# A change to a kernel

A Trainium2 kernel in raw Bass. Each change is traced through the code before it is run; then its result is given, and at the end why.

## The inputs

From the reference program:

~~~python
D_MODEL = 1024
BATCH = 1
SEQ = 256
DEPTH = 2
ATTN_HEAD_DIM = 64
ATTN_HEADS = D_MODEL // 256
ATTN_V_DIM = 2 * ATTN_HEAD_DIM
ATTN_QK_WIDTH = ATTN_HEADS * 2 * ATTN_HEAD_DIM
ATTN_V_WIDTH = ATTN_HEADS * ATTN_V_DIM
Q_BLOCK = 128
ROPE_THETA = 10000.0
SSM_GROUP_CH = 16
SSM_GROUPS = D_MODEL // 32
SSM_WIDTH = SSM_GROUPS * SSM_GROUP_CH
SSM_STATE = 64
SSM_DT_MIN = 1e-3
SSM_DT_MAX = 1e-1
N_BRANCHES = 2
OFF_K = ATTN_QK_WIDTH
OFF_V = OFF_K + ATTN_QK_WIDTH
OFF_U = OFF_V + ATTN_V_WIDTH
OFF_G = OFF_U + SSM_WIDTH
IN_WIDTH = OFF_G + N_BRANCHES * D_MODEL
D_FF = 256 * ((8 * D_MODEL // 3 + 255) // 256)
N_EXPERTS = 8
TOP_K = 2
MOE_BLOCK = 256
RMS_EPS = 1e-6
kernel_name = "hybrid_diffattn_s5_moe_encoder"
_drawn_inputs = setup_inputs
def setup_inputs(seed: int = 0) -> dict:
    key = jax.random.key(seed)
    ks = iter(jax.random.split(key, 40))
    f32 = jnp.float32
    n_dense = (DEPTH + 1) // 2
    n_moe = DEPTH // 2
    def nrm(shape, scale):
        return jax.random.normal(next(ks), shape, f32) * scale
    def gain(shape):
        return 1.0 + nrm(shape, 0.02)
    ssm_p = (DEPTH, 2, SSM_GROUPS, SSM_STATE)
    n_idx = jnp.arange(SSM_STATE, dtype=f32)
    return {
        "x": nrm((BATCH, SEQ, D_MODEL), 1.0),
        "norm_mix": gain((DEPTH, D_MODEL)),
        "w_in": nrm((DEPTH, D_MODEL, IN_WIDTH), D_MODEL ** -0.5),
        "attn_lambda": nrm((DEPTH, 4, ATTN_HEAD_DIM), 0.1),
        "attn_subln": gain((DEPTH, ATTN_V_DIM)),
        "ssm_lam_re": -0.5 + nrm(ssm_p, 0.01),
        "ssm_lam_im": math.pi * n_idx + nrm(ssm_p, 0.01),
        "ssm_log_dt": jax.random.uniform(next(ks), (DEPTH, 2, SSM_GROUPS), f32,
                                         math.log(SSM_DT_MIN), math.log(SSM_DT_MAX)),
        "ssm_b_re": nrm((DEPTH, 2, SSM_GROUPS, SSM_STATE, SSM_GROUP_CH), (2 * SSM_GROUP_CH) ** -0.5),
        "ssm_b_im": nrm((DEPTH, 2, SSM_GROUPS, SSM_STATE, SSM_GROUP_CH), (2 * SSM_GROUP_CH) ** -0.5),
        "ssm_c_re": nrm((DEPTH, 2, SSM_GROUPS, SSM_GROUP_CH, SSM_STATE), (2 * SSM_STATE) ** -0.5),
        "ssm_c_im": nrm((DEPTH, 2, SSM_GROUPS, SSM_GROUP_CH, SSM_STATE), (2 * SSM_STATE) ** -0.5),
        "ssm_d": nrm((DEPTH, SSM_WIDTH), 1.0),
        "w_glu": nrm((DEPTH, SSM_WIDTH, SSM_WIDTH), SSM_WIDTH ** -0.5),
        "w_branch": nrm((DEPTH, N_BRANCHES, ATTN_V_WIDTH, D_MODEL), ATTN_V_WIDTH ** -0.5),
        "w_out": nrm((DEPTH, D_MODEL, D_MODEL), D_MODEL ** -0.5),
        "norm_ffn": gain((DEPTH, D_MODEL)),
        "ffn_w1": nrm((n_dense, D_MODEL, D_FF), D_MODEL ** -0.5),
        "ffn_w3": nrm((n_dense, D_MODEL, D_FF), D_MODEL ** -0.5),
        "ffn_w2": nrm((n_dense, D_FF, D_MODEL), D_FF ** -0.5),
        "moe_router": nrm((n_moe, D_MODEL, N_EXPERTS), D_MODEL ** -0.5),
        "moe_w1": nrm((n_moe, N_EXPERTS, D_MODEL, D_FF), D_MODEL ** -0.5),
        "moe_w3": nrm((n_moe, N_EXPERTS, D_MODEL, D_FF), D_MODEL ** -0.5),
        "moe_w2": nrm((n_moe, N_EXPERTS, D_FF, D_MODEL), D_FF ** -0.5),
        "norm_final": gain((D_MODEL,)),
    }
def setup_inputs(seed=0):
    import zlib
    import numpy as np
    out = dict(_drawn_inputs(seed))
    spreads = {}
    factors = {}
    for name, (base, spread) in spreads.items():
        noise = np.random.default_rng([zlib.crc32(name.encode()), seed]).standard_normal(out[name].shape)
        drawn = base * np.exp(spread * noise) if base else spread * noise
        out[name] = __import__('jax').numpy.asarray(drawn.astype(out[name].dtype))
    for name, factor in factors.items():
        out[name] = (out[name] * factor).astype(out[name].dtype)
    return out
~~~

## The kernel

This version passes the check below. Parts that the changes do not touch are left out, as marked.

~~~python
import math
import concourse.bass as bass
from concourse import mybir
from contextlib import ExitStack
P = 128
SEQ, D = 256, 1024
TH = SEQ // P
KD = D // P
HEADS, HD = 4, 64
WA = HEADS * 2 * HD
NGATE = 2
IN_WIDTH = 4 * WA + NGATE * D
# ... lines 13 to 15 left out
PAIRS, GC, NS = 16, 16, 64
EPS = 1e-6
TW = 2048
RAWS, SPLITS = 11, 3
FC = 256
NCH = D_FF // FC
MIX_TILES, FFN_TILES = 25, 3 * NCH
T_FFN0 = MIX_TILES
T_MIX1 = T_FFN0 + FFN_TILES
T_MOE = T_MIX1 + MIX_TILES
T_MIX = (0, T_MIX1)
C_ID, C_TRI, C_ONE, C_IOTA, C_MASK, C_PAT, C_COS, C_SIN = 0, 128, 256, 384, 512, 640, 672, 800
C_END = 928
W_IN_ORDER = [3, 0, 1, 2, 4, 5, 6, 7]
def mixer_turns():
    names = ["par"]
    for l in range(2):
        names += [(l, "x", g) for g in range(4)] + [(l, "ct", g) for g in range(4)]
        names += [(l, "u", g) for g in range(2)] + [(l, "q", t) for t in range(2)] + [(l, "k", t) for t in range(2)]
        names += [(l, "b", g) for g in range(8)] + [(l, "cb", 0)]
        for s in range(9):
            if s < 8:
                names += [(l, "sc0", s), (l, "sc1", s)]
            if s > 0:
                names.append((l, "o", s - 1))
        names += [(l, "a", t) for t in range(2)] + [(l, "s", t) for t in range(2)] + [(l, "s2", t) for t in range(2)]
        names += [(l, "m", g) for g in range(4)] + [(l, "h", g) for g in range(4)]
    names += ["router", "pos"]
# ... lines 44 to 50 stand in the diff
PJ_PER_LAYER = 15
class Order:
    def __init__(self, eng, sem):
        self.eng, self.sem, self.n, self.turn, self.per = eng, sem, 0, None, 0
    def step(self, ins):
        ins.then_inc(self.sem, 1)
        self.n += 1
        self.eng.wait_ge(self.sem, self.n if self.turn is None else self.turn * self.per + self.n)
    def loop(self, turn, per):
        self.turn, self.per, self.start = turn, per, self.n
    def end(self, trips=None):
        assert self.n - self.start == self.per, (self.n - self.start, self.per)
        self.turn = None
        if trips is not None:
            self.n = self.start + trips * self.per
def build(nc, x, norm_mix, w_in, attn_lambda, attn_subln, ssm_lam_re, ssm_lam_im, ssm_log_dt, ssm_b_re, ssm_b_im,
          ssm_c_re, ssm_c_im, ssm_d, w_glu, w_branch, w_out, norm_ffn, ffn_w1, ffn_w3, ffn_w2, moe_router,
          moe_w1, moe_w3, moe_w2, norm_final, consts, out):
    f32, f32r, i32, u32 = mybir.dt.float32, mybir.dt.float32r, mybir.dt.int32, mybir.dt.uint32
    ACT, ALU, AX = mybir.ActivationFunctionType, mybir.AluOpType, mybir.AxisListType
    MUL, ADD, SUB = ALU.mult, ALU.add, ALU.subtract
    ctx = ExitStack()
    with ctx:
        def sb(name, shape, dt=f32):
            return ctx.enter_context(nc.sbuf_tensor(name, shape, dt))
        def sem(name):
            return ctx.enter_context(nc.semaphore(name))
# ... lines 78 to 80 left out
        at_hi = sb("at_hi", [P, KD, SEQ], f32r)
        at_lo = sb("at_lo", [P, KD, SEQ], f32r)
        ht_hi = sb("ht_hi", [P, 2, SEQ], f32r)
        ht_lo = sb("ht_lo", [P, 2, SEQ], f32r)
# ... lines 85 to 88 left out
        ureg = sb("ureg", [P, TH, WA])
# ... lines 90 to 104 left out
        cblk = area(4096, 4096).rearrange("p (k r d q g h) -> p k r d q g h", k=2, r=2, d=2, q=PAIRS, g=2)
        ut2 = area(8192, 1024).rearrange("p (b c) -> p b c", b=8)
        cbm = area(9216, 256).rearrange("p (b c) -> p b c", b=8)
# ... lines 108 to 123 left out
        craw = [area(c0, 1024).rearrange("p (i a s) -> p i a s", i=8, a=2) for c0 in (8192, TMP + 4096)]
        bpre = gflat.rearrange("p (d r b q t g h) -> p d r b q t g h", d=2, r=2, b=8, q=2, t=2, g=2)
        banks = [ctx.enter_context(nc.psum_tensor(f"bank{i}", [P, 512], f32)) for i in range(8)]
        PJ, PY, PV, TR = banks[0:2], banks[2:4], banks[4:6], banks[6:8]
# ... lines 128 to 136 left out
        tr_free = [sem("tr_free0"), sem("tr_free1")]
        at_hi_ready, at_lo_ready = sem("at_hi_ready"), sem("at_lo_ready")
# ... lines 139 to 147 left out
        zs_ready, zs_used, states_ready, y_done = sem("zs_ready"), sem("zs_used"), sem("states_ready"), sem("y_done")
        max_ready, exp_ready, w_ready, wt_tr, wt_ready = sem("max_ready"), sem("exp_ready"), sem("w_ready"), sem("wt_tr"), sem("wt_ready")
        o_ready, avar_ready, aroot_ready, a_ready = sem("o_ready"), sem("avar_ready"), sem("aroot_ready"), sem("a_ready")
        s_ready, tg_ready, s2_ready, gate_ready, m_ready, x_added = (sem("s_ready"), sem("tg_ready"), sem("s2_ready"),
# ... lines 152 to 172 left out
                return "ab"[j], 0, 0
            c, i = (j - 2) // 3, (j - 2) % 3
            g = c if i == 2 else c + 1
            return "abc"[i], g % NCH, g // NCH
        def moe_full_value(j, turn):
            s = moe_slot(j)
            base = raw_uses(s, T_MOE) if s < 3 else 0
            first = min(i for i in range(FFN_TILES) if moe_slot(i) == s)
            return turn * (32 * FFN_TILES // RAWS) + 32 * (base + (j - first) // RAWS + 1)
        SS, VAR, RT, RI, MX, NB, RS, RR, C1 = 0, 2, 4, 6, 8, 10, 12, 14, 16
        AS, AV, AR, AI, LSUM, LEXP, NLAM = 24, 32, 40, 48, 56, 60, 64
        def col(i, n=1):
            return small[:, i:i + n]
        def row(i, n=1):
            return gflat[0:64, i * P:(i + n) * P]
        lamv = gflat[:, 4 * P:8 * P].rearrange("p (l a b c) -> p l a b c", l=2, a=2, b=2)
        lamp = gflat[:, 26 * P:28 * P].rearrange("p (j c) -> p j c", c=HD)
        R_LR, R_LI, R_DT, R_EDT, R_lr, R_li, R_k, R_red, R_er, R_sn, R_sh, R_t, R_u, R_den, R_am = (
            0, 1, 2, 3, 8, 9, 10, 11, 12, 13, 14, 15, 23, 24, 25)
        PACK = 16
        A_RE, A_IM, CO_RE, CO_IM, COS, SIN, RAD2 = range(7)
        kflat = qk[:, 1, :, :].rearrange("p t c -> p (t c)")
        probs = kflat[:, 0:512].rearrange("p (a k) -> p a k", a=2)
        wdiff = kflat[:, 512:768]
        wdiff_t = kflat[:, 768:1024].rearrange("p (t q) -> p t q", t=2)
        u_rows = ureg[:, :, :].rearrange("p t c -> p (t c)").rearrange("p (q t c) -> p q t c", q=PAIRS, t=TH)
# ... lines 199 to 205 stand in the diff
        free_at, seen = {}, [0, 0]
        for name, n in TURN.items():
            if name != "par" and name[1:] in AT_ORDER:
                free_at[name] = (at_lo_ready, name[0] * AT_PER_LAYER + AT_ORDER[name[1:]] + 1)
            else:
                seen[n % 2] += 1
                free_at[name] = (tr_free[n % 2], seen[n % 2])
        NAME = {n: name for name, n in TURN.items()}
        def at_count(l, kind, g):
            return l * AT_PER_LAYER + AT_ORDER[(kind, g)] + 1
        def wait_read(eng, name):
            s, v = free_at[name]
            eng.wait_ge(s, v)
        def wait_turn(eng, name):
            eng.wait_ge(tr_full, TURN[name] + 1)
            return TR[TURN[name] % 2]
        def use(l, i):
            return PJ_PER_LAYER * l + i
        def pj_read(l, i):
            return (PJ_PER_LAYER - 2) * l + i + 1
        def piece(start, size):
            return gflat[:, start:start + size]
        cols = piece(256, 48).rearrange("p (a t e) -> p a t e", a=2, t=2)
        column = small[:, 72:76].rearrange("p (a t) -> p a t", a=2)
        r_logit = piece(320, 16).rearrange("p (t e) -> p t e", t=2)
        r_best = piece(336, 16).rearrange("p (t e) -> p t e", t=2)
# ... lines 232 to 256 left out
        def _(sp):
# ... lines 258 to 262 left out
            def split_k(slot, w, k0, c0, n):
                kk = TW // n
                dst = raw[:, slot, :].rearrange("p (k c) -> p k c", c=n)
                src = w[k0 * P:(k0 + kk) * P, c0:c0 + n].rearrange("(k p) c -> p k c", p=P)
# ... lines 267 to 351 left out
        def _(pe):
            def mm(o, a, b, start, stop):
                return pe.matmul(o, a, b, start=start, stop=stop)
            def three(o, a_hi, a_lo, b_hi, b_lo, start, stop):
                mm(o, a_hi, b_hi, start, False)
                mm(o, a_hi, b_lo, False, False)
                return mm(o, a_lo, b_hi, False, stop)
            def open_turn(name):
                n = TURN[name]
# ... lines 361 to 363 left out
            def transposes(name, sources):
                bank = open_turn(name)
                for i, src in enumerate(sources):
                    rows = src.shape[0]
                    last = pe.transpose(bank[:, i * rows:(i + 1) * rows], src, ident[0:rows, 0:rows])
                last.then_inc(tr_full, 1)
            def proj(t, l, i, k0, first, last):
                pe.wait_ge(lo_ready, t + 1)
                s = t % SPLITS
                for th in range(TH):
                    if first and i == PJ_PER_LAYER - 1:
                        pe.wait_ge(x_added, 8 * l + th + 1)
                    elif first and i > 0:
                        pe.wait_ge(pj_free[th], pj_read(l, i - 1))
                    for k in range(4):
                        m = three(PJ[th][:, :], at_hi[:, k0 + k, th * P:(th + 1) * P], at_lo[:, k0 + k, th * P:(th + 1) * P],
                                  hi[:, s, k * 512:(k + 1) * 512], lo[:, s, k * 512:(k + 1) * 512],
                                  first and k == 0, last and k == 3)
                    if last and th == 0:
                        m.then_inc(pj0_full, 1)
                m.then_inc(tile_used, 1)
            def heads_of(region, th):
                return [region[:, th, h * P:(h + 1) * P] for h in range(HEADS)]
            def s5_in(l, q):
                if 16 * l + q >= 2:
                    pe.wait_ge(pv_free, 16 * l + q - 1)
                b, r0 = q // 2, (q % 2) * 64
                v = PV[q % 2][:, :].rearrange("p (r d c) -> p r d c", r=2, d=2)
                for d in range(2):
                    for r in range(2):
                        rhs = ut2[r0:r0 + 64, b, :] if d == 0 else ut2[r0:r0 + 64, b, ::-1]
                        m = mm(v[:, r, d, :], bbt[r0:r0 + 64, d, r, b, :], rhs, True, True)
                m.then_inc(pv_full, 1)
# ... lines 397 to 416 stand in the diff
                for c in range(2):
                    bank = open_turn((l, f"sc{c}", j))
                    mm(bank[:, 0:SEQ], q_t[c * HD:(c + 1) * HD, h, th * P:(th + 1) * P],
                       k_t[c * HD:(c + 1) * HD, h, :], True, True).then_inc(tr_full, 1)
            def head_out(l, j):
                h = j // 2
                pe.wait_ge(w_ready, 8 * l + j + 1)
                bank = open_turn((l, "o", j))
                for i in range(2):
                    m = pe.transpose(bank[:, i * P:(i + 1) * P], wdiff[:, i * P:(i + 1) * P], ident)
                m.then_inc(wt_tr, 1)
                pe.wait_ge(wt_ready, 8 * l + j + 1)
                for i in range(2):
                    m = mm(bank[:, 2 * P:3 * P], wdiff_t[:, i, :], vreg[:, i, h * P:(h + 1) * P], i == 0, i == 1)
                m.then_inc(tr_full, 1)
            def mixer(l):
                t = T_MIX[l]
                for g in range(4):
                    pe.wait_ge(xn_ready, 4 * l + g // 2 + 1)
                    transposes((l, "x", g), [xn[:, g // 2, (4 * (g % 2) + i) * P:(4 * (g % 2) + i + 1) * P] for i in range(4)])
                pe.wait_ge(bc_in, BC_LOADS * (l + 1))
                for g in range(4):
                    transposes((l, "ct", g), [craw[g // 2][:, 4 * (g % 2) + i, :, :].rearrange("p a s -> p (a s)") for i in range(4)])
                pe.wait_ge(at_lo_ready, at_count(l, "x", 3))
                proj(t, l, 0, 0, True, False)
                proj(t + 1, l, 0, 4, False, True)
                proj(t + 2, l, 1, 0, True, False)
                proj(t + 3, l, 1, 4, False, True)
                pe.wait_ge(pj_free[1], pj_read(l, 0))
                for g in range(2):
                    transposes((l, "u", g), [u_flat[:, (4 * g + i) * P:(4 * g + i + 1) * P] for i in range(4)])
# ... lines 448 to 450 left out
                for th in range(TH):
                    transposes((l, "q", th), heads_of(qk[:, 0, :, :], th))
# ... lines 453 to 455 left out
                for th in range(TH):
                    transposes((l, "k", th), heads_of(qk[:, 1, :, :], th))
# ... lines 458 to 462 left out
                for q in range(PAIRS):
                    b, q2 = q // 2, q % 2
                    for d in range(2):
                        r0 = q2 * 64 + d * 32
                        for r in range(2):
                            m = mm(bank[r0:r0 + 32, b * 32:(b + 1) * 32],
                                   bpre[:, d, r, b, q2, 1 - d, :, :].rearrange("p g h -> p (g h)"),
                                   cblk[:, 0, r, d, q, :, :].rearrange("p g h -> p (g h)"), r == 0, r == 1)
                m.then_inc(tr_full, 1)
                wait_read(pe, (l, "b", 6))
                wait_read(pe, (l, "b", 7))
                wait_read(pe, (l, "u", 0))
                wait_read(pe, (l, "u", 1))
                wait_read(pe, (l, "k", 0))
                wait_read(pe, (l, "k", 1))
                wait_read(pe, (l, "q", 1))
                for s in range(8):
                    s5_in(l, 2 * s)
                    s5_in(l, 2 * s + 1)
                    scores(l, s)
                    proj(t + 8 + s, l, 4 + s // 2, 4 * (s % 2), s % 2 == 0, s % 2 == 1)
                    if s == 0:
                        wait_read(pe, (l, "cb", 0))
                        pe.wait_ge(pj_free[1], pj_read(l, 3))
                    if s > 0:
                        head_out(l, s - 1)
                        s5_out(l, 2 * s - 2)
                        s5_out(l, 2 * s - 1)
                head_out(l, 7)
                s5_out(l, 14)
                s5_out(l, 15)
                pe.wait_ge(a_ready, 2 * l + 2)
                for th in range(TH):
                    transposes((l, "a", th), heads_of(areg, th))
                pe.wait_ge(at_lo_ready, at_count(l, "a", 1))
                proj(t + 16, l, 8, 0, True, True)
# ... lines 499 to 508 stand in the diff
                proj(t + 19, l, 11, 4, True, True)
                proj(t + 20, l, 12, 4, True, True)
                pe.wait_ge(m_ready, 4 * l + 4)
                for g in range(4):
                    transposes((l, "m", g), [gates[:, g // 2, 0, (4 * (g % 2) + i) * P:(4 * (g % 2) + i + 1) * P] for i in range(4)])
                pe.wait_ge(at_lo_ready, at_count(l, "m", 3))
                for n in range(2):
                    proj(t + 21 + 2 * n, l, 13 + n, 0, True, False)
                    proj(t + 22 + 2 * n, l, 13 + n, 4, False, True)
                for g in range(4):
                    pe.wait_ge(xn_ready, 4 * l + 2 + g // 2 + 1)
                    transposes((l, "h", g), [xn[:, g // 2, (4 * (g % 2) + i) * P:(4 * (g % 2) + i + 1) * P] for i in range(4)])
                pe.wait_ge(at_lo_ready, at_count(l, "h", 3))
            pe.wait_ge(loads, 32)
            pe.wait_ge(dve_par, 1)
            transposes("par", [row(PACK + i) for i in range(7)])
            mixer(0)
            def up2(c, a_tile, a_slot, b_tile, b_slot):
                pe.wait_ge(lo_ready, a_tile + 1)
                if c is not None:
                    pe.wait_ge(h_done, c)
                for th in range(TH):
                    for k in range(4):
                        m = three(PJ[th][:, :], at_hi[:, k, th * P:(th + 1) * P], at_lo[:, k, th * P:(th + 1) * P],
                                  hi[:, a_slot, k * 512:(k + 1) * 512], lo[:, a_slot, k * 512:(k + 1) * 512], k == 0, False)
                m.then_inc(tile_used, 1)
# ... lines 535 to 537 left out
                for th in range(TH):
                    for k in range(4):
                        m = three(PJ[th][:, :], at_hi[:, 4 + k, th * P:(th + 1) * P], at_lo[:, 4 + k, th * P:(th + 1) * P],
# ... lines 541 to 544 left out
            def hidden_t2(done):
                pe.wait_ge(h_done, done)
                for th in range(TH):
                    for f in range(2):
                        m = pe.transpose(TR[0][:, f * SEQ + th * P:f * SEQ + (th + 1) * P],
# ... lines 550 to 573 left out
            for th in range(TH):
                for k in range(KD):
                    for i, a in enumerate((at_hi, at_lo)):
                        m = mm(bank[:, th * 8:(th + 1) * 8], a[:, k, th * P:(th + 1) * P].bitcast(f32), router[:, k, :],
# ... lines 578 to 582 left out
            mm(bank[:, 0:8], tri, sel[:, 0, :], True, True)
            mm(bank[:, 8:16], tri, sel[:, 1, :], True, False)
            mm(bank[:, 8:16], ones, sel[:, 0, :], False, True)
            mm(bank[:, 16:24], ones, sel[:, 0, :], True, False)
            mm(bank[:, 16:24], ones, sel[:, 1, :], False, True).then_inc(tr_full, 1)
            def gather():
                for k in range(KD):
                    for th in range(TH):
                        m = mm(banks[4 + k // 4][:, (k % 4) * P:(k % 4 + 1) * P], xn[:, th, k * P:(k + 1) * P],
                               place[:, th, :], th == 0, th == 1)
                m.then_inc(xe_full, 1)
            def up(b, c, half):
                j = 3 * c - 1 + half if c > 0 else half
                s = (T_MOE + j) % SPLITS
                pe.wait_ge(lo_ready, b * FFN_TILES + (T_MOE + j + 1))
                if half == 0 and c == NCH - 1:
                    pe.wait_ge(gt_ready, b + 1)
                if half == 0 and c == NCH:
                    pe.wait_ge(xe_lo_ready, b + 2)
                for k in range(4):
                    m = three(h_bank(c)[:, :], at_hi[:, 4 * half + k, 0:P], at_lo[:, 4 * half + k, 0:P],
                              hi[:, s, k * 512:(k + 1) * 512], lo[:, s, k * 512:(k + 1) * 512],
                              half == 0 and k == 0, half == 1 and k == 3)
# ... lines 606 to 626 left out
            def combine(b):
                pe.wait_ge(gt_ready, b + 1)
                pe.wait_ge(ye_ready, b + 1)
                for i, bank in enumerate(comb_banks):
                    th, n = i // 2, i % 2
                    mm(bank[:, :], ht_hi[:, th, P:2 * P], at_hi[:, 4 * n:4 * n + 4, P:2 * P], True, False)
                    mm(bank[:, :], ht_hi[:, th, P:2 * P], at_lo[:, 4 * n:4 * n + 4, P:2 * P], False, True).then_inc(comb_full, 1)
            def expert_step(b, c, final=False):
# ... lines 635 to 641 left out
                if c == 3:
                    for th in range(TH):
                        pe.transpose(TR[1][:, th * P:(th + 1) * P], place[:, th, :], ident)
                    for th in range(TH):
                        m = mm(TR[1][:, TH * P:TH * P + 1], place[:, th, :], column[:, 1, th:th + 1], th == 0, th == 1)
# ... lines 647 to 655 left out
            for half in range(2):
                up(0, 0, half)
# ... lines 658 to 666 left out
        def _(act):
            own = Order(act, act_own)
            def split(t, full_sem, full, src, slot, after=True):
# ... lines 670 to 672 left out
                act.activation(hi[:, slot, :], src, ACT.Copy).then_inc(hi_ready, 1)
# ... lines 674 to 679 left out
            def at_part(l, kind, g, k0, kn, c0, scale=1.0):
                bank = wait_turn(act, (l, kind, g))
                act.activation(at_hi[:, k0:k0 + kn, c0:c0 + P], bank[:, 0:kn * P].rearrange("p (k c) -> p k c", k=kn),
                               ACT.Copy, scale=scale).then_inc(at_hi_ready, 1)
# ... lines 684 to 691 left out
            def evac(name, dst, bank_cols=512):
                bank = wait_turn(act, name)
                act.activation(dst, bank[:, 0:bank_cols], ACT.Copy).then_inc(tr_free[TURN[name] % 2], 1)
# ... lines 695 to 702 left out
            def probs_of(l, j):
                act.wait_ge(max_ready, 8 * l + j + 1)
                for c in range(2):
                    m = act.activation(probs[:, c, :], TR[TURN[(l, f"sc{c}", j)] % 2][:, 0:SEQ], ACT.Exp, bias=col(NB + c),
                                       scale=HD ** -0.5, accum_out=col(RS + c))
                m.then_inc(exp_ready, 1)
            def head_back(l, j):
                name = (l, "o", j)
                bank = TR[TURN[name] % 2]
                act.wait_ge(wt_tr, 8 * l + j + 1)
                act.activation(wdiff_t, bank[:, 0:2 * P].rearrange("p (t q) -> p t q", t=2), ACT.Copy).then_inc(wt_ready, 1)
                wait_turn(act, name)
                h, th = j // 2, j % 2
                own.step(act.activation(areg[:, th, h * P:(h + 1) * P], bank[:, 2 * P:3 * P], ACT.Copy))
                act.activation(bank[:, 2 * P:3 * P], bank[:, 2 * P:3 * P], ACT.Square,
                               accum_out=col(AS + j)).then_inc(tr_free[TURN[name] % 2], 1)
            def lay_blocks(l):
                act.wait_ge(mats_ready, 2 * l + 1)
                for d in range(2):
                    for kind, src in enumerate((bbar, babar)):
                        t = (1 - d) if kind == 0 else d
                        for g in range(2):
                            for r in range(2):
                                rows = slice(64 * g, 64 * (g + 1))
                                act.activation(bpre[rows, d, r, :, :, t, g, :].rearrange("p b q h -> p (b q) h"),
                                               src[rows, r, d * PAIRS:(d + 1) * PAIRS, :], ACT.Copy)
                act.wait_ge(mats_ready, 2 * l + 2)
                for kind, src in enumerate((ctr, cabar)):
                    for r in range(2):
                        for g in range(2):
                            rows = slice(64 * g, 64 * (g + 1))
                            m = act.activation(cblk[rows, kind, r, :, :, g, :].rearrange("p d q h -> p (d q) h"),
                                               src[rows, r, :, :], ACT.Copy, scale=1.0 if r == 0 else -1.0)
                m.then_inc(blocks_ready, 1)
            def mixer(l):
# ... lines 738 to 740 left out
                for g in range(4):
                    at_part(l, "x", g, 4 * (g % 2), 4, (g // 2) * P)
                for g in range(4):
                    bank = wait_turn(act, (l, "ct", g))
                    r, d = g // 2, g % 2
                    for odd in range(2):
                        rows = slice(64 * odd, 64 * (odd + 1))
                        m = act.activation(ctr[rows, r, d * PAIRS:(d + 1) * PAIRS, :],
                                           bank[rows, :].rearrange("p (j g h) -> p j g h", g=2, h=GC)[:, :, odd, :], ACT.Copy)
                    m.then_inc(tr_free[TURN[(l, "ct", g)] % 2], 1)
                for s in range(3):
                    split_static(t + s + 2)
                    if s == 1:
                        from_pj(l, 0, t + 1, lambda th: u_rows[:, :, th, :], ACT.Copy,
                                view=lambda b: b.rearrange("p (q c) -> p q c", q=PAIRS))
                split_static(t + 5)
                for g in range(2):
                    evac((l, "u", g), ut2[:, 4 * g:4 * g + 4, :].rearrange("p b c -> p (b c)"))
                split_static(t + 6)
                split_static(t + 7)
                for th in range(TH):
                    evac_heads(l, "q", th, q_t)
                split_static(t + 8)
                split_static(t + 9)
                from_pj(l, 3, t + 7, lambda th: vreg[:, th, :], ACT.Copy)
                for th in range(TH):
                    evac_heads(l, "k", th, k_t)
                lay_blocks(l)
                bflat = area(0, 4096)
                for g in range(0, 8, 2):
                    evac((l, "b", g), bflat[:, g * 512:(g + 1) * 512])
                for s in range(8):
                    split_static(t + 10 + s)
                    probs_of(l, s)
                    if s % 2 == 1:
                        i = 4 + s // 2
                        g, n = (i - 4) // 2, (i - 4) % 2
                        from_pj(l, i, t + 8 + s, lambda th: gates[:, th, g, n * 512:(n + 1) * 512], ACT.Tanh, scale=0.5)
                    if s > 0:
                        head_back(l, s - 1)
                head_back(l, 7)
                act.wait_ge(avar_ready, l + 1)
                act.activation(col(AR, 8), col(AV, 8), ACT.Sqrt).then_inc(aroot_ready, 1)
                for th in range(TH):
                    at_part(l, "a", th, 0, 4, th * P)
                load_gain(norm_ffn[l, :])
# ... lines 787 to 796 stand in the diff
                for th in range(TH):
                    at_part(l, "s2", th, 4, 4, th * P, scale=0.5)
                split_static(t + 21)
                split_static(t + 22)
                act.wait_ge(tile_used, t + 21)
                for g in range(4):
                    at_part(l, "m", g, 4 * (g % 2), 4, (g // 2) * P, scale=0.5)
                split_static(t + 23)
                split_static(t + 24)
                for i in range(2):
                    if l == 0:
                        split_static(t + 25 + i)
                    else:
                        split_moe(0, i)
                act.wait_ge(x_added, 8 * l + 4)
                squares(2 * l + 1)
                for g in range(4):
                    at_part(l, "h", g, 4 * (g % 2), 4, (g // 2) * P)
                load_gain(norm_mix[1, :] if l == 0 else norm_final)
            def evac_heads(l, kind, th, dst):
                bank = wait_turn(act, (l, kind, th))
                act.activation(dst[:, :, th * P:(th + 1) * P], bank[:, :].rearrange("p (h s) -> p h s", h=HEADS),
                               ACT.Copy).then_inc(tr_free[TURN[(l, kind, th)] % 2], 1)
            load_gain(norm_mix[0, :])
            act.dma_start(row(R_LR), ssm_lam_re.rearrange("l d (q g) s -> (l d q) (g s)", g=2)).then_inc(rows_in, 16)
            act.dma_start(row(R_LI), ssm_lam_im.rearrange("l d (q g) s -> (l d q) (g s)", g=2)).then_inc(rows_in, 16)
            act.dma_start(row(R_DT)[:, 0:2], ssm_log_dt.rearrange("l d (q g) -> (l d q) g", g=2)).then_inc(rows_in, 16)
# ... lines 824 to 843 left out
            def hidden_hi(n, cols):
                act.wait_ge(ht_tr, n)
                act.activation(ht_hi[:, :, 0:cols], TR[0][:, 0:2 * cols].rearrange("p (f s) -> p f s", f=2),
                               ACT.Copy).then_inc(ht_hi_ready, 1)
            t = T_FFN0
            def ffn_turn(c, used):
# ... lines 850 to 856 left out
                hidden_hi(c + 1, SEQ)
# ... lines 858 to 862 left out
            hidden_hi(NCH, SEQ)
# ... lines 864 to 871 left out
            def gathered(n):
                act.wait_ge(xe_full, n)
                for g in range(2):
                    m = act.activation(at_hi[:, 4 * g:4 * g + 4, 0:P], banks[4 + g][:, :].rearrange("p (k c) -> p k c", k=4), ACT.Copy)
# ... lines 876 to 879 left out
            def result_hi(b, used):
                act.wait_ge(tile_used, used)
                for n in range(2):
                    m = act.activation(at_hi[:, 4 * n:4 * n + 4, P:2 * P], PY[n][:, :].rearrange("p (k c) -> p k c", k=4),
                                       ACT.Copy, scale=place_gate)
                m.then_inc(ye_hi_ready, 1)
            def expert_step(b, c, final=False):
# ... lines 887 to 891 left out
                if c == 3:
                    act.wait_ge(pg_full, b + 1)
                    act.activation(ht_hi[:, :, P:2 * P], TR[1][:, 0:SEQ].rearrange("p (t c) -> p t c", t=TH), ACT.Copy)
                    act.activation(place_gate, TR[1][:, SEQ:SEQ + 1], ACT.Copy).then_inc(gt_ready, 1)
# ... lines 896 to 917 left out
        def _(dve):
            own = Order(dve, dve_own)
            tt, ts, stt = dve.tensor_tensor, dve.tensor_scalar, dve.scalar_tensor_tensor
            def split(t, slot, src):
                dve.wait_ge(hi_ready, t + 1)
                tt(lo[:, slot, :], src, hi[:, slot, :].bitcast(f32), SUB).then_inc(lo_ready, 1)
# ... lines 924 to 927 left out
            def at_part(l, kind, g, k0, kn, c0, scale=None):
                bank = TR[TURN[(l, kind, g)] % 2]
                dve.wait_ge(at_hi_ready, at_count(l, kind, g))
                src = bank[:, 0:kn * P].rearrange("p (k c) -> p k c", k=kn)
                dst, first = at_lo[:, k0:k0 + kn, c0:c0 + P], at_hi[:, k0:k0 + kn, c0:c0 + P].bitcast(f32)
                if scale is None:
                    tt(dst, src, first, SUB).then_inc(at_lo_ready, 1)
                else:
                    stt(dst, src, scale, first, MUL, SUB).then_inc(at_lo_ready, 1)
            def norm(stage, done):
# ... lines 938 to 942 left out
                for th in range(TH):
                    stt(xn[:, th, :], xres[:, th, :], col(RI + th), gain, MUL, MUL).then_inc(done, 1)
# ... lines 945 to 961 left out
            def phases(l, q):
# ... lines 963 to 968 left out
                tt(w[:, 0, :], w[:, 0, :], php[0], SUB)
                tt(w[:, 1, :], php[1], php[2], ADD).then_inc(wtab_ready, 1)
            def s5_scan(l, q):
# ... lines 972 to 980 left out
                own.step(tt(rot1[:, 1, :], rot1[:, 1, :], rot2[:, 1, :], SUB))
                if n > 0:
                    dve.wait_ge(zs_used, n)
                for r in range(2):
                    for d in range(2):
                        half = slice(d * P, (d + 1) * P)
                        j = 32 * l + d * PAIRS + q
                        m = dve.tensor_tensor_scan(zs[:, r, half], par[:, RAD2, j:j + 1].broadcast_to([P, P]),
                                                   rot1[:, r, half], 0.0, MUL, ADD)
                m.then_inc(zs_ready, 1)
            def row_max(l, j):
                for c in range(2):
                    bank = wait_turn(dve, (l, f"sc{c}", j))
                    own.step(dve.tensor_reduce(col(MX + c), bank[:, 0:SEQ], AX.X, ALU.max))
                ts(col(NB, 2), col(MX, 2), -(HD ** -0.5), None, MUL).then_inc(max_ready, 1)
            def softmax_difference(l, j):
                names = [(l, f"sc{c}", j) for c in range(2)]
                dve.wait_ge(exp_ready, 8 * l + j + 1)
                dve.reciprocal(col(RR, 2), col(RS, 2)).then_inc(tr_free[TURN[names[0]] % 2], 1)
                wait_read(dve, names[0])
                own.step(tt(col(C1), col(RR + 1), col(NLAM + l), MUL))
                ts(probs[:, 1, :], probs[:, 1, :], col(C1), None, MUL).then_inc(tr_free[TURN[names[1]] % 2], 1)
# ... lines 1003 to 1005 left out
                stt(wdiff, probs[:, 0, :], col(RR), probs[:, 1, :], MUL, ADD).then_inc(w_ready, 1)
            def gated(l, i, tile, g, n):
                for th in range(TH):
# ... lines 1009 to 1013 left out
                    stt(z, z, 1.0, PJ[th][:, :], ADD, MUL).then_inc(pj_free[th], 1)
# ... lines 1015 to 1026 left out
            def mixer(l):
                t = T_MIX[l]
                for g in range(4):
                    at_part(l, "x", g, 4 * (g % 2), 4, (g // 2) * P)
# ... lines 1031 to 1039 left out
                for g in range(1, 8, 2):
                    bank = wait_turn(dve, (l, "b", g))
                    dve.tensor_copy(bflat[:, g * 512:(g + 1) * 512], bank[:, :]).then_inc(tr_free[TURN[(l, "b", g)] % 2], 1)
                dve.wait_ge(dskip_in, 16 * 8)
                own.step(tt(cbm, cst[:, C_PAT:C_PAT + 32].unsqueeze(1).broadcast_to([P, 8, 32]),
                            dskip[:, l, :].unsqueeze(2).broadcast_to([P, 8, 32]), MUL))
                bank = wait_turn(dve, (l, "cb", 0))
                tt(cbm, cbm, bank[:, 0:256].rearrange("p (b c) -> p b c", b=8), ADD).then_inc(tr_free[TURN[(l, "cb", 0)] % 2], 1)
                phases(l, 0)
                for s in range(8):
                    split_static(t + 10 + s)
                    row_max(l, s)
                    s5_scan(l, 2 * s)
                    phases(l, 2 * s + 1)
                    softmax_difference(l, s)
                    s5_scan(l, 2 * s + 1)
                    if s < 7:
                        phases(l, 2 * s + 2)
                wait_read(dve, (l, "o", 6))
                wait_read(dve, (l, "o", 7))
                ts(col(AV, 8), col(AS, 8), 1.0 / P, EPS, MUL, ADD).then_inc(avar_ready, 1)
                dve.wait_ge(aroot_ready, l + 1)
                own.step(dve.reciprocal(col(AI, 8), col(AR, 8)))
                inv = col(AI, 8).rearrange("p (h t) -> p t h", t=2)
                for th in range(TH):
                    z = areg[:, th, :].rearrange("p (h c) -> p h c", h=HEADS)
                    own.step(tt(z, z, inv[:, th, :].unsqueeze(2).broadcast_to([P, HEADS, P]), MUL))
                    tt(z, z, subln[:, l, :].unsqueeze(1).broadcast_to([P, HEADS, P]), MUL).then_inc(a_ready, 1)
                for th in range(TH):
                    at_part(l, "a", th, 0, 4, th * P)
                split_static(t + 18)
                gated(l, 8, t + 16, 0, 0)
# ... lines 1072 to 1082 stand in the diff
                gated(l, 11, t + 19, 1, 0)
                split_static(t + 22)
                gated(l, 12, t + 20, 1, 1)
                for g in range(4):
                    at_part(l, "m", g, 4 * (g % 2), 4, (g // 2) * P, scale=0.5)
                split_static(t + 23)
                split_static(t + 24)
                add_out(l, 13, t + 22, 0)
                for i in range(2):
                    if l == 0:
                        split_static(t + 25 + i)
                    else:
                        split_moe(0, i)
                add_out(l, 14, t + 24, 1)
                norm(2 * l + 1, xn_ready)
                for g in range(4):
                    at_part(l, "h", g, 4 * (g % 2), 4, (g // 2) * P)
            TWO_PI_A = 6.28125
            TWO_PI_B = round((2 * math.pi - TWO_PI_A) * 2 ** 20) / 2 ** 20
            TWO_PI_C = 2 * math.pi - TWO_PI_A - TWO_PI_B
            MAGIC = 1.5 * 2.0 ** 23
            norm(0, xn_ready)
            split_static(0)
            split_static(1)
            dve.wait_ge(act_par, 1)
            dt = row(R_EDT)[:, 0:2].unsqueeze(2).broadcast_to([64, 2, 64])
            def halves(ap):
# ... lines 1110 to 1114 left out
            own.step(stt(row(R_red), row(R_k), -TWO_PI_A, row(R_li), MUL, ADD))
            own.step(stt(row(R_red), row(R_k), -TWO_PI_B, row(R_red), MUL, ADD))
            own.step(stt(row(R_red), row(R_k), -TWO_PI_C, row(R_red), MUL, ADD))
# ... lines 1118 to 1122 left out
            own.step(tt(col(NLAM, 2), le[:, :, 1], le[:, :, 0], SUB))
# ... lines 1124 to 1146 left out
            own.step(tt(row(R_t), row(R_t), row(R_u), SUB))
            tt(co_im, row(R_t), row(R_den), MUL).then_inc(dve_par, 1)
            bank = wait_turn(dve, "par")
            dve.tensor_copy(par[:, :, :].rearrange("p i j -> p (i j)"), bank[:, 0:448]).then_inc(tr_free[TURN["par"] % 2], 1)
# ... lines 1151 to 1158 left out
            def hidden_lo(n, cols):
                dve.wait_ge(ht_hi_ready, n)
                tt(ht_lo[:, :, 0:cols], TR[0][:, 0:2 * cols].rearrange("p (f s) -> p f s", f=2),
                   ht_hi[:, :, 0:cols].bitcast(f32), SUB).then_inc(ht_lo_ready, 1)
# ... lines 1163 to 1169 left out
            hidden_lo(1, SEQ)
            with dve.Fori(1, NCH - 1) as c:
# ... lines 1172 to 1175 left out
                hidden_lo(c + 1, SEQ)
            hidden2(2 * NCH - 1, NCH - 1, False)
            split_static(T_MIX1 - 1)
            hidden_lo(NCH, SEQ)
# ... lines 1180 to 1188 left out
            dve.tensor_copy(r_logit, bank[:, 0:16].rearrange("p (t e) -> p t e", t=2)).then_inc(tr_free[TURN["router"] % 2], 1)
# ... lines 1190 to 1193 left out
            tt(r_diff, r_best[:, :, 1], r_best[:, :, 0], SUB).then_inc(sel_early, 1)
# ... lines 1195 to 1211 left out
            own.step(stt(r_pos, pos, 1.0, sel, ADD, MUL))
            own.step(ts(cols[:, 0, :, 0:NE], r_pos, -1.0, None, ADD))
            ts(r_over, bank[:, 16:24], float(P), None, ALU.is_gt).then_inc(tr_free[TURN["pos"] % 2], 1)
# ... lines 1215 to 1219 left out
            for k in range(MAXB - NE):
                own.step(stt(r_one, r_rank, float(k + 1), r_over, ALU.is_equal, MUL))
# ... lines 1222 to 1234 left out
            def gathered(n):
                dve.wait_ge(xe_hi_ready, n)
                for g in range(2):
                    m = tt(at_lo[:, 4 * g:4 * g + 4, 0:P], banks[4 + g][:, :].rearrange("p (k c) -> p k c", k=4),
                           at_hi[:, 4 * g:4 * g + 4, 0:P].bitcast(f32), SUB)
# ... lines 1240 to 1247 left out
            def result_lo(b):
                dve.wait_ge(ye_hi_ready, b + 1)
                for n in range(2):
                    m = stt(at_lo[:, 4 * n:4 * n + 4, P:2 * P], PY[n][:, :].rearrange("p (k c) -> p k c", k=4), place_gate,
                            at_hi[:, 4 * n:4 * n + 4, P:2 * P].bitcast(f32), MUL, SUB)
# ... lines 1253 to 1297 left out
            for th in range(TH):
                stt(xn[:, th, :], xres[:, th, :], col(RI + th), gain, MUL, MUL).then_inc(final_ready, 1)
        @block.gpsimd
        def _(pool):
            own = Order(pool, pool_own)
            tt = pool.tensor_tensor
            def cmul(out_re, out_im, a, a_swapped, b_re, b_im, t1, t2):
                tt(t1, a, b_re, MUL)
                own.step(tt(t2, a_swapped, b_im, MUL))
                tt(out_re, t1[:, 0], t2[:, 0], SUB)
# ... lines 1308 to 1317 left out
            def load_dskip(l):
                for q2 in range(2):
                    for t in range(2):
                        r0 = q2 * 64 + t * 32
                        pool.dma_start(dskip[r0:r0 + 32, l, :],
# ... lines 1323 to 1375 left out
            def turn_forward(l, q):
# ... lines 1377 to 1382 left out
                for po, z, r in ((po1, zs, 0), (po2, zs[:, ::-1, :], 1)):
                    for d in range(2):
                        half = slice(d * P, (d + 1) * P)
                        dst = po[:, :, 0:P] if d == 0 else po[:, :, 2 * P - 1:P - 1:-1]
                        m = tt(dst, z[:, :, half], w[:, r:r + 1, half].broadcast_to([P, 2, P]), MUL)
# ... lines 1388 to 1391 left out
                tt(xs[:, 0, 1:2 * P + 1], po1[:, 0, :], po2[:, 0, :], SUB)
# ... lines 1393 to 1398 left out
            for l in range(2):
                if l == 1:
                    pool.wait_ge(y_done, PAIRS)
                    load_matrices(1)
                    pool.wait_ge(at_lo_ready, at_count(0, "m", 3))
# ... lines 1404 to 1417 left out
def shape_constants():
# ... lines 1419 to 1426 left out
    half = HD // 2
    freq = (1.0 / (np.float32(10000.0) ** (np.arange(half, dtype=np.float32) / np.float32(half)))).astype(np.float32)
# ... lines 1429 to 1433 left out
def kernel(**inputs):
# ... lines 1435 to 1444 left out
    args.append(nc.dram_tensor("out_0_dram", (1, SEQ, D), _mybir.dt.float32, kind="ExternalOutput").ap())
# ... lines 1446 to 1448 left out
~~~

## The check

Each version is built for the chip and then run in the instruction-level simulator with its race detector on. The run must end, and the outputs must be finite and agree with the reference within bounds. A version can fail by a data race, a semaphore race, a deadlock, NaN or inf, wrong values, a read of memory that it has not written, or a refusal by the build. The simulator fills memory that was never written with NaN and refuses most reads of bytes that still belong to an earlier tile. The race detector takes semaphore waits and drains, with what follows from them, as order. Queue order serves between TensorE's matmuls and transposes, except in the row-tile case below; on another engine it does not order a compute instruction's write after an earlier compute instruction's read, whatever the distance. It also counts as data races, when nothing orders them, two engines on one PSUM bank and 32-partition quadrant, reads included; two matmuls from different row tiles of one tiling mode into one bank and quadrant; and two Pool instructions in which different Q7 cores both read or both write the same 16 partitions, the cores being counted from each operand's start partition. A wait on an engine's compute instruction covers its earlier compute instructions. Most reads of SBUF or PSUM bytes last written under another tensor's name are refused, padding included.

## Change 1, to the kernel above

~~~diff
--- before.py
+++ after.py
@@ -44,7 +44,7 @@
     return {name: n for n, name in enumerate(names)}
 TURN = mixer_turns()
 AT_ORDER = {name: n for n, name in enumerate(
-    [("x", g) for g in range(4)] + [("a", t) for t in range(2)] + [("s", t) for t in range(2)]
+    [("x", g) for g in range(4)] + [("a", t) for t in range(2)] + [("sa", i) for i in range(2)]
     + [("s2", t) for t in range(2)] + [("m", g) for g in range(4)] + [("h", g) for g in range(4)])}
 AT_PER_LAYER = len(AT_ORDER)
 AHEAD = 8
@@ -199,7 +199,7 @@
         u_flat = ureg[:, :, :].rearrange("p t c -> p (t c)")
         q_t = u_flat.rearrange("p (h s) -> p h s", h=HEADS)
         k_t = qk[:, 0, :, :].rearrange("p t c -> p (t c)").rearrange("p (h s) -> p h s", h=HEADS)
-        s_act = ureg
+        s_t = u_flat.rearrange("p (k s) -> p k s", k=4)
         s_gated = qk[:, 0, :, :]
         a_flat = areg[:, :, :].rearrange("p t c -> p (t c)")
         v_flat = vreg[:, :, :].rearrange("p t c -> p (t c)")
@@ -397,20 +397,20 @@
             def s5_out(l, q):
                 pe.wait_ge(states_ready, 16 * l + q + 1)
                 xs = xst[q % 2]
-                b = q // 2
-                for th in range(TH):
-                    o = PY[th][:, q * 32:(q + 1) * 32]
+                b, k, c0 = q // 2, q // 4, (q % 4) * 32
+                for th in range(TH):
+                    o = PY[th][c0:c0 + 32, k * P:(k + 1) * P]
                     kinds = ((0, 1), (1, 0)) if th == 0 else ((0, 0), (1, 1))
                     n = 0
                     for d, entering in kinds:
                         for r in range(2):
                             states = xs[:, r, d, 0:P] if entering != d else xs[:, r, d, 1:P + 1]
-                            mm(o, states, cblk[:, entering, r, d, q, :, :].rearrange("p g h -> p (g h)"), n == 0, False)
+                            mm(o, cblk[:, entering, r, d, q, :, :].rearrange("p g h -> p (g h)"), states, n == 0, False)
                             n += 1
                     if th == 0 and 16 * l + q > 0:
                         pe.wait_ge(y_done, 16 * l + q)
                     r0 = (q % 2) * 64 + th * 32
-                    m = mm(o, ut2[r0:r0 + 32, b, :], cbm[r0:r0 + 32, b, :], False, True)
+                    m = mm(o, cbm[r0:r0 + 32, b, :], ut2[r0:r0 + 32, b, :], False, True)
                 m.then_inc(y_done, 1)
             def scores(l, j):
                 h, th = j // 2, j % 2
@@ -499,10 +499,11 @@
                 proj(t + 17, l, 9, 0, True, True)
                 pe.wait_ge(s_ready, 2 * l + 2)
                 for th in range(TH):
-                    transposes((l, "s", th), heads_of(s_act, th))
-                pe.wait_ge(at_lo_ready, at_count(l, "s", 1))
+                    transposes((l, "s", th), [s_t[:, k, th * P:(th + 1) * P] for k in range(4)])
+                pe.wait_ge(at_lo_ready, at_count(l, "sa", 1))
                 proj(t + 18, l, 10, 4, True, True)
-                pe.wait_ge(s2_ready, 2 * l + 2)
+                for th in range(TH):
+                    wait_read(pe, (l, "s", th))
                 for th in range(TH):
                     transposes((l, "s2", th), heads_of(s_gated, th))
                 pe.wait_ge(at_lo_ready, at_count(l, "s2", 1))
@@ -787,10 +788,13 @@
                 split_static(t + 18)
                 act.wait_ge(y_done, PAIRS * (l + 1))
                 for th in range(TH):
-                    act.activation(s_act[:, th, :], PY[th][:, :], ACT.Gelu).then_inc(s_ready, 1)
+                    act.activation(s_t[:, :, th * P:(th + 1) * P], PY[th][:, :].rearrange("p (k s) -> p k s", k=4),
+                                   ACT.Gelu).then_inc(s_ready, 1)
+                for th in range(TH):
+                    act.wait_ge(s_ready, 2 * l + th + 1)
+                    act.activation(at_hi[:, 4:8, th * P:(th + 1) * P], s_t[:, :, th * P:(th + 1) * P],
+                                   ACT.Copy).then_inc(at_hi_ready, 1)
                 split_static(t + 19)
-                for th in range(TH):
-                    at_part(l, "s", th, 4, 4, th * P)
                 split_static(t + 20)
                 from_pj(l, 10, t + 18, lambda th: s_gated[:, th, :], ACT.Tanh, scale=0.5)
                 act.wait_ge(tile_used, t + 19)
@@ -1072,11 +1076,15 @@
                 split_static(t + 19)
                 gated(l, 9, t + 17, 0, 1)
                 for th in range(TH):
-                    at_part(l, "s", th, 4, 4, th * P)
+                    half = slice(th * P, (th + 1) * P)
+                    dve.wait_ge(at_hi_ready, at_count(l, "sa", th))
+                    tt(at_lo[:, 4:8, half], s_t[:, :, half], at_hi[:, 4:8, half].bitcast(f32), SUB).then_inc(at_lo_ready, 1)
                 split_static(t + 20)
                 for th in range(TH):
                     dve.wait_ge(pj_free[th], pj_read(l, 10))
-                    stt(s_gated[:, th, :], s_gated[:, th, :], 1.0, s_act[:, th, :], ADD, MUL).then_inc(s2_ready, 1)
+                    bank = wait_turn(dve, (l, "s", th))
+                    stt(s_gated[:, th, :], s_gated[:, th, :], 1.0, bank[:, :], ADD,
+                        MUL).then_inc(tr_free[TURN[(l, "s", th)] % 2], 1)
                 for th in range(TH):
                     at_part(l, "s2", th, 4, 4, th * P, scale=0.5)
                 split_static(t + 21)
~~~

### Trace

1. The hunks, in order.
- `AT_ORDER`: the two `("s", t)` keys become `("sa", i)`. This touches `at_hi_ready`/`at_lo_ready` values and, through `free_at`, the release semaphore of the two "s" turns.
- `s_act = ureg` becomes `s_t`, a `[128, 4, 256]` view of `ureg`.
- `s5_out`: operands swapped; output is `PY[th][c0:c0+32, k*P:(k+1)*P]`.
- PE mixer: "s" transposes read `s_t`; waits become `at_count(l, "sa", 1)` and `wait_read(pe, (l, "s", th))` in place of `s2_ready`.
- ACT: Gelu into `s_t`, then a copy of `s_t` into `at_hi[:, 4:8]`; the two `at_part` "s" calls go.
- DVE: `at_lo` is taken from `s_t - at_hi`; the gating `stt` reads the "s" turn's PSUM bank and increments `tr_free`.

2. Shapes in `s5_out`. The states operand is `[128, 128]` and now moves; `cblk[...]` is `[128, 32]` and is stationary, so the output is `[32, 128]`. `cbm[r0:r0+32, b, :]` is `[32, 32]` and `ut2[r0:r0+32, b, :]` is `[32, 128]`, because `ut2` is 1024/8 = 128 wide. Output again `[32, 128]`. Each product is the transpose of the old one. q=0: partitions 0–31, columns 0–127. q=6: c0=64, k=1, columns 128–255. q=15: c0=96, k=3, columns 384–511. All 16 blocks tile the 128 x 512 bank once. Starts are 0/32/64/96 with M=32, the column-tile positions, and r0 is a legal row start.

3. Does a start flag destroy another block's sum? The Trainium skill's PSUM page says that `first_mm` clears bits, not data, over the bank times the written quadrants. q=4 starts in quadrant 0 of `PY[0]`, where q=0 is already complete in columns 0–127; its data stays and nothing adds to it again. Within a group n==0 starts, three state matmuls add, then the `cbm` matmul adds with start False on columns whose bits are set. Groups are not interleaved in one bank. Closed.

4. Row tiles. Do the K=32 matmuls meet in one bank and quadrant? q=0 uses row tiles 0 (`PY[0]`) and 32 (`PY[1]`); q=1 uses 64 and 96. In the new layout q=0 and q=1 are even in different quadrants, but q=1 (64) and q=4 (0) also differ in quadrant; a same-quadrant pair is q and q+4, both with the same q%2, hence the same row tile. In addition `pe.wait_ge(y_done, 16 * l + q)` stands before the first `cbm` matmul of every q but the first; `y_done` is on th=1's last matmul and covers earlier ones. The state matmuls use all 128 rows, another tiling mode with a single row tile. Closed.

5. Channel and token order. Gelu reads `PY[th]` as `[p, 4, 128]` and writes `s_t[:, :, th*P:(th+1)*P]`, `[128, 4, 128]`. Channel q*32+j = k*128 + (c0+j), so `s_t[c, k, token]` is chunk k, row c. That is the layout `at_hi[:, 4+k, token]` had from transposing `heads_of(s_act, th)`. Transposing `s_t[:, k, half]` into `bank[:, k*128:...]` gives tokens by 512 channels, the layout of the old `s_act[:, th, :]`. Closed by the index equality.

6. `ureg` bytes. `q_t` lives there too, read by PE in `scores`. ACT writes `s_t` after `act.wait_ge(y_done, PAIRS * (l + 1))`: 16, then 32. `scores(l, 7)` is issued before `s5_out(l, 15)`, so that wait covers it. All 1024 columns of `s_t` are written before PE transposes, which wait `s_ready` 2l+2.

7. ACT's own read after write: `act.wait_ge(s_ready, 2 * l + th + 1)`. Values l=0: 1, 2; l=1: 3, 4, two increments per layer, both issued earlier on ACT. No self-block.

8. Writing `at_hi[:, 4:8]`: who still reads it? The last k0=4 projection before is t+15 (s=7), ahead of `s5_out(l, 15)`; t+16 and t+17 read chunks 0–3. The `y_done` wait covers t+15. The DVE's `at_lo[:, 4:8]` write follows `at_hi_ready`, which follows the same ACT wait. Next overwrite, "s2", is after `act.wait_ge(tile_used, t + 19)`, so t+18 has read; that projection had waited for the DVE's sa reads through `at_lo_ready`. Closed.

9. Counts. Per layer: x 1–4, a 5–6, sa 7–8, s2 9–10, m 11–14, h 15–18; l=1 adds 18. ACT order: a, sa, s2, m, h; DVE the same. Each new instruction increments once. The values match.

10. `free_at` for "s". `("s", t)` has left `AT_ORDER`, so the else branch gives `tr_free[n % 2]` with `seen` advanced by one. The new `stt` increments `tr_free[TURN[(l, "s", th)] % 2]` once per th. "sa" is no TURN name. Could another increment meet the wait? Earlier same-bank increments come from turns through "o"; the DVE has waited on `(l, "o", 6)` and `(l, "o", 7)` before producing "a". Later ones come from turns opened after PE's `wait_read` on both "s" turns. Ordered. The body of `open_turn` that waits for the bank is left out.

11. Gating `stt`: `s_gated` is SBUF, `bank[:, :]` is one PSUM input, both `[128, 512]`, output SBUF. One PSUM tensor input is legal on VectorE by the PSUM page. `wait_turn(dve, (l, "s", th))` orders it after the transposes. No ACT instruction now reads that bank, and PE returns to it for "s2" only after `tr_free`. PE's old need, `s_gated` complete before transposing, is met because `tr_free` is on the very `stt` that writes it.

12. New `tt`: `s_t` and `at_hi` bitcast, both SBUF at partition 0, same quadrant. The `at_hi_ready` wait covers ACT's earlier Gelu and copy.

13. Deadlock walk at the tail. ACT: split t+18, `y_done`, Gelus, copies, split t+19 (slot of t+16), split t+20 (slot of t+17), `from_pj` 10. PE: proj t+16; proj t+17 needs `pj_free` from DVE `gated(l, 8)`; "s" transposes need Gelu; proj t+18 needs sa on DVE. DVE: split t+18, gated 8, split t+19 (needs ACT past the copies), gated 9 (needs t+17), sa, split t+20 (needs t+17 used), then `pj_free` for 10 from t+18, then the `tr_full` count already given. PE then passes `wait_read`. No cycle.

14. Removed `s2_ready` increments: the only printed wait on it is removed too. Whether a left-out line names `s2_ready` or `s_act` cannot be settled here.

15. Layer 1 overwrites `ureg` by `from_pj(l, 0, ...)` on ACT. Layer-0 readers of `s_t`: PE transposes, the DVE `tt` and the ACT copy. All precede, by `at_hi_ready` to DVE, `at_lo_ready` to PE, and proj's full signal back to ACT, that write. `PY` for layer 1 is written after PE's `s_ready` 2 wait. Closed.

16. Weighing. No fault found. The riskiest new access is the DVE read of the "s" bank under a changed release semaphore; `then_inc(tr_free[TURN[(l, "s", th)] % 2], 1)` together with `wait_read(pe, (l, "s", th))` closes it. The residue is left-out lines. The forecast is that the version passes.

Verdict before the run: it passes the check (chance of passing: 88 in 100).

### Result

The version passed the check.

## Why change 1 passed

A near version failed with a data race:

~~~text
PsumBankConflict: PSUM bank conflict (core 0): PE WRITE(bank2) and the earlier PE WRITE(bank2) both use PSUM bank 2, partitions 0-31, and nothing orders them: the earlier instruction is PE instruction #428 and engine PE is only synchronized with PE instructions through #421. PSUM collision: two Tensor Engine matmuls from different row tiles (stationary operands at SBUF partitions 0 and 32, tiling mode 32x32) write the same PSUM bank quadrant (partitions 0-31 and 0-31) without ordering. The PE array runs different row tiles of one tiling mode concurrently; on trn2 this is NRT error 1004 (PSUM_COLLISION) at 4 or more fp32 columns per matmul and silently wrong sums at 1-2 columns.
[cut]
~~~

From that version to this one (the hunks that bear on the fault; 2 others are left out):

~~~diff
--- before.py
+++ after.py
@@ -400,5 +400,5 @@
                 b, k, c0 = q // 2, q // 4, (q % 4) * 32
                 for th in range(TH):
-                    o = PY[k // 2][c0:c0 + 32, (k % 2) * SEQ + th * P:(k % 2) * SEQ + (th + 1) * P]
+                    o = PY[th][c0:c0 + 32, k * P:(k + 1) * P]
                     kinds = ((0, 1), (1, 0)) if th == 0 else ((0, 0), (1, 1))
                     n = 0
~~~

The place that could most easily break is the skip matmul in `s5_out`, `mm(o, cbm[r0:r0 + 32, b, :], ut2[r0:r0 + 32, b, :], False, True)`. Its stationary operand starts at `r0 = (q % 2) * 64 + th * 32`, so for one q the two th values sit in different row tiles (0 and 32 when q is even), while both outputs start at the same `c0`.

The line that keeps this right is `o = PY[th][c0:c0 + 32, k * P:(k + 1) * P]`: th=0 and th=1 write different banks. In one bank and quadrant only values of q that are equal modulo 4 meet; they have the same q%2 and th, hence the same row tile. Neighbouring q differ in quadrant.

The near version used `PY[k // 2]`, so for q=0 both halves went to `PY[0]`, partitions 0-31, from row tiles 0 and 32. `PY` is `banks[2:4]`, so that is the message's bank 2, and "SBUF partitions 0 and 32, tiling mode 32x32" is this `cbm` pair. The `y_done` wait stands only under `th == 0`, so nothing orders the two.

The rule is in the message and the PSUM page: different row tiles of one tiling mode may not write one bank and quadrant unordered. The two sources agree.

The trace in hindsight. Step 4 decided it: a same-quadrant pair in one bank is q and q+4, with the same row tile. It named q=0's row tiles with `PY[0]` and `PY[1]`, the separation the near version lost.

In step 4, "q=1 (64) and q=4 (0) also differ in quadrant" is true, but the numbers in brackets are row starts; the output quadrants start at c0=32 and c0=0.



Steps 10 and 14 rested on left-out lines (`open_turn`, other uses of `s2_ready` or `s_act`). The pass settles those doubts for the simulator; a chip was not run.

To carry over. When matmul operands are swapped so that the output's partitions come from another index, list for each PSUM bank and 32-partition quadrant the start partitions and tiling modes of the stationary operands that write it, and check that unordered writers of one tiling mode share one row tile.
